# A change to a kernel

A Trainium2 kernel in raw Bass. Each change is traced through the code before it is run; then its result is given, and at the end why.

## The inputs

From the reference program:

~~~python
D_MODEL = 1024
BATCH = 1
SEQ = 512
DEPTH = 1
GRID_W = 64
CTX_LEN = 256
D_A = D_MODEL
HEAD_A = 64
H_A = D_A // HEAD_A
R_W = 64
R_A = 64
R_G = 128
SHIFT_W = 3
GN_EPS = 64e-5
D_B = D_MODEL
CHUNK = 128
G_B = 8
C_B = D_B // G_B
N_EXP = 16
CAP_FACTOR = 2
D_FF = 2 * D_MODEL
N_RWKV = 3 * D_A + 2 * R_W + 2 * R_A + R_G
N_IN = N_RWKV + 2 * D_B + 2 * D_MODEL
ALPHA = (2 * DEPTH) ** 0.25
BETA = (8 * DEPTH) ** -0.25
LN_EPS = 1e-5
_first_inputs = first_inputs
_narrow_inputs = first_inputs
DEPTH_2 = 2
N_EVEN = (DEPTH_2 + 1) // 2
N_ODD = DEPTH_2 // 2
EPS = 1e-6
DA_HEADS = 4
DA_HEAD_DIM = 64
DA_WIDTH = DA_HEADS * 2 * DA_HEAD_DIM
Q_BLOCK = 128
T5_BUCKETS = 32
T5_MAX_DIST = 128
LRU_WIDTH = D_MODEL // 2
LRU_BLOCKS = 8
LRU_BLOCK = LRU_WIDTH // LRU_BLOCKS
CONV_W = 4
CONV_PAD = (2, 1)
LRU_C = 8.0
EVEN_IN = 4 * DA_WIDTH + 2 * LRU_WIDTH
EVEN_MIX = DA_WIDTH + LRU_WIDTH
NA_HEADS = 16
NA_HEAD_DIM = 64
NA_WIDTH = NA_HEADS * NA_HEAD_DIM
NA_WIN_R = 8
NA_WIN_C = 16
def setup_inputs(seed=0):
    out = dict(first_inputs(seed))
    for name, value in second_inputs(seed + 1).items():
        if name != "x":
            out[name + "_2"] = value
    return out
def setup_inputs(seed=0):
    import zlib
    import numpy as np
    out = dict(_drawn_inputs(seed))
    spreads = {}
    factors = {'ada_b_2': 6.959,
     'norm_g_2': 8.0,
     'final_g_2': 8.519,
     't5_table_2': 8.0,
     'da_lam_2': 8.0,
     'da_subln_g_2': 8.0,
     'lru_conv_b_2': 8.0,
     'lru_w_a_2': 3.358,
     'lru_b_a_2': 47.69,
     'lru_b_x_2': 8.0,
     'na_rpb_2': 8.0}
    for name, (base, spread) in spreads.items():
        noise = np.random.default_rng([zlib.crc32(name.encode()), seed]).standard_normal(out[name].shape)
        drawn = base * np.exp(spread * noise) if base else spread * noise
        out[name] = __import__('jax').numpy.asarray(drawn.astype(out[name].dtype))
    for name, factor in factors.items():
        out[name] = (out[name] * factor).astype(out[name].dtype)
    return out
~~~

## The kernel

This version passes the check below. Parts that the changes do not touch are left out, as marked.

~~~python
from contextlib import ExitStack
import concourse.bass as bass
import numpy as np
from concourse import mybir
F32 = mybir.dt.float32
ALU = mybir.AluOpType
ACT = mybir.ActivationFunctionType
AX = mybir.AxisListType
P = 128
T, TC, D = 512, 256, 1024
TA = T + TC
KT = D // P
# ... lines 13 to 31 left out
class Core:
    def __init__(self, nc, A, stack):
        self.nc, self.A, self.stack = nc, A, stack
        self.bank = [stack.enter_context(nc.psum_tensor(f"bank{i}", [P, 512], F32)) for i in range(8)]
        self.ident = self.sb("ident", [P, P])
# ... lines 37 to 48 left out
    def sb(self, name, shape, stack=None):
        return (stack or self.stack).enter_context(self.nc.sbuf_tensor(name, shape, F32))
# ... lines 51 to 55 left out
class Conditioning:
    W = 512
    def __init__(self, k, s, name, chunks, ring, row_banks, mod_bank):
        self.k, self.chunks, self.ring, self.row_banks = k, chunks, ring, row_banks
# ... lines 60 to 62 left out
        self.w_in = [k.sem(f"{name}_w{i}") for i in range(len(ring))]
        self.used, self.row_moved, self.turned, self.added = (k.sem(f"{name}_{x}") for x in "used row_moved turned added".split())
    def load(self, sp, i):
        R, (w, c) = len(self.ring), self.chunks[i]
        if i >= R:
            sp.wait_ge(self.used, i - R + 1)
        sp.dma_start(self.ring[i % R].rearrange("p (j n) -> p j n", j=KT),
                     w.rearrange("(p j) n -> p j n", j=KT)[:, :, c:c + self.W]).then_inc(self.w_in[i % R], 16)
    def product(self, pe, i):
        k, R = self.k, len(self.ring)
        pe.wait_ge(self.w_in[i % R], 16 * (i // R + 1))
        if i >= 2:
            pe.wait_ge(self.row_moved, i - 1)
        w = self.ring[i % R].rearrange("p (j n) -> p j n", j=KT)
        for j in range(KT):
            g = 32 * (j % 4)
            last = pe.matmul(k.bank[self.row_banks[i % 2]][g:g + 32, :], k.sT[:, j, :], w[:, j, :],
                             start=(j < 4), stop=(j >= 4), skip_group_check=True)
        last.then_inc(self.used, 1)
        if i:
            self.to_channels(pe, i - 1)
    def to_channels(self, pe, i):
        pe.wait_ge(self.row_moved, i + 1)
        for f in range(self.W // P):
            for g in range(0, P, 32):
                last = pe.matmul(self.out[g:g + 32, i * self.W // P + f, :], self.row[:, i % 2, f * P + g:f * P + g + 32], self.k.sel[:],
                                 start=True, stop=True, skip_group_check=True)
        last.then_inc(self.turned, 1)
    def move_row(self, act, i):
        act.wait_ge(self.used, i + 1)
        if i >= 2:
            act.wait_ge(self.turned, i - 1)
        act.activation(self.row[:, i % 2, :], self.k.bank[self.row_banks[i % 2]][:], ACT.Copy).then_inc(self.row_moved, 1)
    def add_bias(self, dve, chunks, at, bias):
        per = self.W // P
        n = len(chunks) * per
# ... lines 99 to 104 stand in the diff
        self.k, self.chunks = k, chunks
        per = self.W // P
        self.out = bank[:, 0:per * len(chunks)]
        self.w = k.sb("ws_w", [P, 2, KT // 2, self.W], s)
        self.sums = loose.rearrange("p (a n) -> p a n", a=self.SUMS)
        self.half_in = [k.sem(f"ws_half_in{h}") for h in range(2)]
        self.half_read = [k.sem(f"ws_half_read{h}") for h in range(2)]
        self.summed, self.turned, self.added, self.steps = (k.sem("ws_" + x) for x in "summed turned added steps".split())
        self.own = None
    def load(self, sp, i):
        w, c, _ = self.chunks[i]
        rows = w.rearrange("(p h j) n -> p h j n", h=2, j=KT // 2)
        for h in range(2):
            if i:
                sp.wait_ge(self.half_read[h], i)
            sp.dma_start(self.w[:, h], rows[:, h, :, c:c + self.W]).then_inc(self.half_in[h], 16)
    def weigh(self, dve, i):
        own = self.own = self.own or Steps(dve, self.steps)
        _, _, which = self.chunks[i]
        acc = self.sums[:, i % self.SUMS, :]
        if i >= self.SUMS:
            dve.wait_ge(self.turned, i - self.SUMS + 1)
        for j in range(KT):
            h = j // (KT // 2)
            if j % (KT // 2) == 0:
                dve.wait_ge(self.half_in[h], 16 * (i + 1))
            w, factor = self.w[:, h, j % (KT // 2), :], self.k.sT[:, j, which:which + 1]
            if j == 0:
                own.last(dve.tensor_scalar(acc, w, factor, None, ALU.mult))
            elif j < KT - 1:
                own.last(dve.scalar_tensor_tensor(acc, w, factor, acc, ALU.mult, ALU.add))
            else:
                dve.scalar_tensor_tensor(acc, w, factor, acc, ALU.mult, ALU.add).then_inc(self.summed, 1)
            if j == KT // 2 - 1:
                dve.sem_inc(self.half_read[0], 1)
        dve.wait_ge(self.summed, i + 1)
        dve.sem_inc(self.half_read[1], 1)
    def to_channels(self, pe, i):
        pe.wait_ge(self.summed, i + 1)
        per = self.W // P
        for f in range(per):
            for g in range(4):
                c = slice(32 * g, 32 * g + 32)
                last = pe.matmul(self.out[c, i * per + f:i * per + f + 1], self.sums[:, i % self.SUMS, f * P + 32 * g:f * P + 32 * g + 32],
                                 self.k.ones[:, 0:1], start=True, stop=True, skip_group_check=True)
        last.then_inc(self.turned, 1)
    def add_bias(self, dve, chunks, at, bias):
        per, which = self.W // P, self.chunks[chunks[0]][2]
        n, lo = len(chunks) * per, chunks[0] * per
# ... lines 154 to 156 left out
def stage_modulated_norm(k, hT, w_low, low_loaded, masks, sc):
# ... lines 158 to 160 left out
    S = {n: k.sem("n1_" + n) for n in names}
    own_d, own_p = k.sem("n1_dve"), k.sem("n1_pool")
    with ExitStack() as s, nc.Block() as block:
# ... lines 164 to 180 left out
        cond = Conditioning(k, s, "c1", [(A["ada_w"][0], c) for c in range(0, 2 * D, 512)], [r[:] for r in ring], (5, 6), 0)
        chunks = range(len(cond.chunks))
# ... lines 183 to 187 left out
        ROWS_BANK, TURN_BANK = 7, (1, 2, 3, 4)
        @block.sync
        def _(sp):
# ... lines 191 to 194 left out
            cond.load(sp, 0)
            cond.load(sp, 1)
            for dst, src in small:
                sp.dma_start(dst, src).then_inc(S["rows_in"], 16)
            cond.load(sp, 2)
            cond.load(sp, 3)
# ... lines 201 to 203 left out
        def _(pool):
            own = Steps(pool, own_p)
            pool.memset(k.sT[:], 0.0).then_inc(S["pad_made"], 1)
            pool.memset(k.ident[:], 0.0).then_inc(k.ident_made, 1)
            pool.memset(k.ones[:], 1.0).then_inc(k.ident_made, 1)
            pool.wait_ge(k.ident_made, 2)
            pool.affine_select(out=k.ident[:], in_=k.ident[:], compare_op=ALU.not_equal, fill=1.0, base=0,
# ... lines 211 to 218 left out
        def _(act):
# ... lines 220 to 234 left out
            cond.move_row(act, 0)
# ... lines 236 to 241 left out
            cond.move_row(act, 1)
            evict(3)
            evict(4)
            cond.move_row(act, 2)
            evict(5)
            cond.move_row(act, 3)
        @block.vector
        def _(dve):
# ... lines 250 to 257 left out
            own.then(dve.scalar_tensor_tensor(masks["center"][:], k.head_ones[:], -1.0 / HEAD, k.ident[:], ALU.mult, ALU.add))
            own.then(dve.tensor_tensor(masks["id64"][:], k.ident[:, 0:HEAD], k.ident[:, HEAD:P], ALU.add))
# ... lines 260 to 274 left out
            normalise(1)
            sums(3)
            normalise(2)
            sums(4)
            normalise(3)
            sums(5)
            normalise(4)
            normalise(5)
            dve.wait_ge(S["rows_turned"], 2)
            own.then(dve.tensor_copy(k.cols1[:], k.bank[ROWS_BANK][:, 0:112]))
            own.then(dve.tensor_copy(k.cols2[:], k.bank[ROWS_BANK][:, 112:182]))
            own.settle()
            cond.add_bias(dve, chunks, 0, 0)
            dve.wait_ge(cond.added, 1)
            dve.tensor_scalar(sc[:], k.mod[:, KT:2 * KT, :], 1.0, None, ALU.add).then_inc(S["scaled"], 1)
        @block.tensor
        def _(pe):
            def turn(t):
                pe.wait_ge(S["normed"], t + 1)
                for half in range(2):
                    n = 2 * t + half
                    if n >= 4:
                        pe.wait_ge(S["evicted"], n - 3)
                    for j in range(4):
                        c = (4 * half + j) * P
                        last = pe.transpose(k.bank[TURN_BANK[n % 4]][:, j * P:j * P + P], xt[:, t, c:c + P], k.ident[:])
                    last.then_inc(S["turned"], 1)
            pe.wait_ge(k.ident_made, 3)
            pe.wait_ge(S["c_silu"], 1)
            pe.wait_ge(S["sel_made"], 1)
            cond.product(pe, 0)
            turn(0)
            turn(1)
            cond.product(pe, 1)
            turn(2)
            turn(3)
# ... lines 311 to 321 stand in the diff
    own.settle()
    for dst, z, n in parts:
        own.then(dve.scalar_tensor_tensor(dst[:, 1:n], z[:, 0:n - 1], w[0], dst[:, 1:n], ALU.mult, ALU.add))
    own.settle()
    for dst, z, n in parts:
        own.then(dve.scalar_tensor_tensor(dst[:, 0:n - 1], z[:, 1:n], w[2], dst[:, 0:n - 1], ALU.mult, ALU.add))
    own.settle()
MERGE_V = N_RWKV + D
STEPS = TA // HEAD
CTX_STEPS = TC // HEAD
LEVELS = 5
MASK_COPIES = 3
def scan_masks(k, s):
    return dict(
        part=k.sb("m_part", [P, 2, 2, 2, HEAD], s),
        pair=k.sb("m_pair", [P, HEAD], s),
        level=k.sb("m_level", [P, LEVELS, HEAD], s),
        id64=k.sb("m_id64", [P, HEAD], s),
        center=k.sb("m_center", [P, P], s),
        made=k.sem("masks_made"),
        copied=k.sem("masks_copied"),
    )
def make_scan_masks(pool, own, m):
    lower = slice(0, HEAD)
    own.then(pool.memset(m["pair"][lower, :], 0.0))
    own.then(pool.memset(m["part"][lower], 1.0))
    own.then(pool.memset(m["level"][lower], 0.0))
    own.settle()
    for l in range(LEVELS):
        b = 2 << l
        v = m["level"][lower, l, :].rearrange("p (n e i) -> p n e i", e=2, i=b)
        own.then(pool.memset(v[:, :, 0, :], 1.0))
    own.settle()
    def keep(view, base, pattern, mult, fill=0.0, op=ALU.is_ge):
        return own.then(pool.affine_select(out=view, in_=view, compare_op=op, fill=fill, base=base,
                                           pattern=pattern, channel_multiplier=mult))
# ... lines 358 to 409 left out
def stage_scan(k, hT, w_low, low_loaded, th, da, sg, ya, spare, m, first_chunk, first_loaded, loose, h_scale):
    nc, A = k.nc, k.A
    bank = k.bank
# ... lines 413 to 416 left out
    S = {n: k.sem("scan_" + n) for n in names}
# ... lines 418 to 423 left out
    with ExitStack() as s:
# ... lines 425 to 455 left out
        flat = spare[:].rearrange("p n c -> p (n c)")
# ... lines 457 to 505 left out
        def _(pe):
            mm = pe.matmul
            def turn_params(j):
                if live(j):
                    pe.wait_ge(S["p_loaded"], 160 * (j + 1))
                    o = sc.take(pe, "par", j)
                    sc.fill(pe.transpose(o[:, 0:18], prow[:], k.ident[0:18, 0:18]), "par", j)
# ... lines 513 to 556 left out
            def squares(j):
# ... lines 558 to 561 left out
                for t in range(NT):
                    for g in range(0, P, 32):
                        last = mm(o[g:g + 32, 2 * t:2 * t + 2], sqj[:, t * P + g:t * P + g + 32], k.head_ones[:, ::HEAD],
                                  start=True, stop=True, skip_group_check=True)
                sc.fill(last, "ks", j)
            def spread_inverse(j):
# ... lines 568 to 570 left out
                for i in range(2):
                    o = sc.take(pe, "inverse", j, i)
                    for t in range(4 * i, min(4 * i + 4, NT)):
                        last = pe.transpose(o[:, (t - 4 * i) * P:(t - 4 * i + 1) * P], sqj[:, t * P:t * P + P], k.ident[:])
# ... lines 575 to 704 left out
            def right_part(j, n, i, d):
# ... lines 706 to 708 left out
                for h, c in zip(H, O):
                    last = mm(RIGHT[c, cs(d)], left[h], right[h], start=(i == d == 0), stop=(i == 1 or n == 0), skip_group_check=True)
# ... lines 711 to 735 left out
            def solve(j, n):
# ... lines 737 to 741 left out
                for d in range(2):
                    for h, c in zip(H, O):
                        last = mm(RU[h, cs(2 + d)], XT[c, n // 4, n % 4 * 2 + d, :], rn[c, d, :], start=(n == STEPS - 1 and d == 0), stop=True, skip_group_check=True)
# ... lines 745 to 753 left out
            def carry(j, n, d):
                for h in H:
                    mm(DZ[h, cs(d)], tokK[h, n, d, :], tokV[h, n, d, :], start=(d == 0), stop=False, skip_group_check=True)
            def read_out(j, n):
# ... lines 758 to 762 left out
                if n < STEPS - 1:
                    for d in range(2):
                        for h in H:
                            last = mm(DZ[h, cs(d)], tokB[h, n, d, :], U[h, d, :], start=False, stop=True, skip_group_check=True)
# ... lines 767 to 772 left out
            def read_values(j, n, d, i):
# ... lines 774 to 777 left out
                for h in H:
                    last = mm(Y[h, cs(t)], left[h], right[h], start=(n == CTX_STEPS and d == 0 and i == 0), stop=(i == 2), skip_group_check=True)
# ... lines 780 to 790 left out
            def variance(j):
# ... lines 792 to 795 left out
                for t in range(NX):
                    for g in range(0, P, 32):
                        last = mm(o[g:g + 32, 2 * t:2 * t + 2], ysq[:, t * P + g:t * P + g + 32], k.head_ones[:, ::HEAD],
                                  start=True, stop=True, skip_group_check=True)
                sc.fill(last, "var", j)
            def spread_rstd(j):
# ... lines 802 to 805 left out
                for t in range(NX):
                    last = pe.transpose(o[:, t * P:t * P + P], ysq[:, t * P:t * P + P], k.ident[:])
# ... lines 808 to 969 left out
        def _(sp):
# ... lines 971 to 1020 left out
        def _(act):
# ... lines 1022 to 1090 left out
            def widen(j):
                if live(j):
                    act.wait_ge(S["ss_inv"], j + 1)
                    f(sqj.rearrange("p (n c) -> p n c", c=HEAD), length[:].rearrange("p t h -> p (t h)").unsqueeze(2).to_broadcast([P, 2 * NT, HEAD]),
# ... lines 1095 to 1134 left out
            def beside(j, at):
# ... lines 1136 to 1174 left out
                if at == (1, 4, 1):
                    x0(j, 2)
                    widen(b)
                    if j == KT - 1:
# ... lines 1179 to 1182 left out
                        f(spare[:, t, 0:512], bank[o][:], ACT.Copy).then_inc(S["ahead_moved"], 1)
# ... lines 1184 to 1201 left out
            def widen_rstd(j):
                if live(j):
                    act.wait_ge(S["rstd_done"], j + 1)
                    f(ysq[:].rearrange("p (n c) -> p n c", c=HEAD), rstd[:].unsqueeze(2).to_broadcast([P, 2 * NX, HEAD]),
# ... lines 1206 to 1241 left out
        def _(pool):
# ... lines 1243 to 1248 left out
            def xt0(j, g):
# ... lines 1250 to 1253 left out
                wide = lambda v: v.unsqueeze(1).to_broadcast([P, 8, HEAD])
# ... lines 1255 to 1312 left out
        def _(dve):
# ... lines 1314 to 1316 left out
            def mask(j, g, l):
                if live(j):
                    dve.wait_ge(S["prod"], level_no(j, g, l))
                    tt(pm[:], INV[:].rearrange("p (q t) -> p q t", q=8), m["level"][:, l, :].unsqueeze(1).to_broadcast([P, 8, HEAD]),
# ... lines 1321 to 1332 left out
            def state(j, n):
                if live(j) and n < STEPS - 1:
                    scale = lambda n: g2[:, j % 2, :, n:n + 1].to_broadcast([P, 2, HEAD])
# ... lines 1336 to 1581 left out
def stage_merge(k, hT, ya, x1, retired, first_chunk, first_loaded, ring1, u, ys, gates, xn, aff, ring, w_in_ex, loose):
    nc, A = k.nc, k.A
    bank = k.bank
# ... lines 1585 to 1589 left out
    made_ahead = [t for t, _ in AHEAD]
# ... lines 1591 to 1605 left out
    ADA = [(A["ada_w"][0], c, 0) for c in range(2 * D, 6 * D, 512)]
# ... lines 1607 to 1615 left out
    S = {n: k.sem("mg_" + n) for n in names}
    w_loaded = [first_loaded, k.sem("mg_w1"), k.sem("mg_w2")]
    own_d = k.sem("mg_dve")
    with ExitStack() as s, nc.Block() as block:
# ... lines 1620 to 1636 left out
        cond = WeighedSums(k, s, ADA, bank[6], loose)
# ... lines 1638 to 1643 left out
        def _(pool):
            nc._clear_and_free_semaphores(pool, retired)
        @block.sync
        def _(sp):
            for c, src in enumerate(chunks):
                if c in (1, 2):
                    sp.dma_start(slots[c][:], src.rearrange("(j p) n -> p j n", p=P)).then_inc(w_loaded[c], 16)
                if c == 1:
                    cond.load(sp, 0)
# ... lines 1653 to 1659 left out
                for n in CONDS_LOADED_BEHIND.get(c, ()):
                    if n:
                        cond.load(sp, n)
# ... lines 1663 to 1677 left out
        def _(pe):
            mm = pe.matmul
            def turn(t):
# ... lines 1681 to 1686 left out
                for half in range(2):
                    for j in range(4):
                        c = (4 * half + j) * P
                        last = pe.transpose(bank[TURN[half]][:, j * P:j * P + P], xn[:, t, c:c + P], k.ident[:])
                    last.then_inc(S["turned"], 1)
            def logits(t):
# ... lines 1693 to 1695 left out
                for j in range(KT):
                    for g in range(0, P, 32):
                        last = mm(bank[LOGITS][g:g + 32, t * N_EXP:t * N_EXP + N_EXP], tokens_turned[:, j, t * P + g:t * P + g + 32],
                                  router[:, j, :], start=(j == 0), stop=(j == KT - 1), skip_group_check=True)
                last.then_inc(S["logits"], 1)
            for i, (kind, n, c) in enumerate(outs):
                if (kind, n) == ("u", 0):
                    pe.wait_ge(S["sgu_in"], 64)
                    for half in range(2):
                        for g in range(4):
                            last = pe.transpose(bank[7 - 2 * half][:, g * P:g * P + P], sw[:, 4 * half + g, :], k.ident[:])
# ... lines 1707 to 1726 left out
                        pe.wait_ge(S["v_normed"], NX)
                    for t in range(NX):
                        last = mm(o[:, t * P:t * P + P], v[:, t, n * P:n * P + P], swT[:, n, :], start=True, stop=True)
                elif kind in ("a", "b"):
                    if kind == "b" and n == 0:
                        pe.wait_ge(S["moved_dve"], nth[at["mix", 7]])
                        pe.wait_ge(S["sc2_made"], 1)
                        for r in range(4):
                            for j in range(4):
                                channel = 4 * (r % 2) + j
                                column = k.mod[:, 3 * KT + channel, 0:1] if r // 2 else sc2[:, channel:channel + 1]
                                last = mm(bank[4 + r][:, j * P:j * P + P], column.to_broadcast([P, P]), k.ident[:], start=True, stop=True)
                            last.then_inc(S["rows_mm"], 1)
                    if kind == "b" and n == 2:
                        pe.wait_ge(S["diag_made"], KT)
                        pe.wait_ge(S["rows_moved"], 4)
                        for h in range(2):
                            for j in range(4):
                                last = mm(bank[7 - 2 * h][:, j * P:j * P + P], k.ones[:], diag[:, 4 * h + j, :], start=True, stop=True)
                            last.then_inc(S["row_mm"], 1)
                    src = ya if kind == "a" else ys
                    for j in range(KT):
                        last = mm(o, w[:, j, f], src[:, j, :], start=(j == 0), stop=(j == KT - 1))
                else:
                    if n == 0:
                        pe.wait_ge(S["moved_dve"], nth[at["b", 6]])
                    for j in range(KT):
                        if n == 0 and j == KT - 1:
                            pe.wait_ge(S["moved_dve"], nth[at["b", 7]])
                        last = mm(o, u[:, j, f], w[:, j, :], start=(j == 0), stop=(j == KT - 1))
                last.then_inc(S["made"], 1)
                for q in conds_turned.get(i, ()):
                    cond.to_channels(pe, q)
                if kind == "y":
                    h, t = n // NX, n % NX
                    if h == 0 and t >= 2:
# ... lines 1763 to 1771 stand in the diff
                if mover[i] != "act":
                    continue
                act.wait_ge(S["made"], i + 1)
                if kind == "v":
                    dst, fn = v[:, n % NX, n // NX * 512:n // NX * 512 + 512], ACT.Gelu
                elif kind == "u":
                    dst, fn = u[:, n, :], ACT.Gelu
                else:
                    dst, fn = gates[:, n, :], ACT.Sigmoid
                    if n == 0:
                        act.wait_ge(S["w_turned"], 2)
                if i == 0:
                    src = dst
                elif i < len(AHEAD):
                    src = bank[AHEAD[i][1]][:]
                else:
                    src = bank[i % NB][:]
                act.activation(dst, src, fn).then_inc(S["moved_act"], 1)
                if (kind, n) == ("u", 7):
                    act.wait_ge(S["stats"], NX + 1)
                    act.activation(rs[:], mv[:, :, 1], ACT.Sqrt, bias=eps[:, 0:1]).then_inc(S["std"], 1)
            for r in range(4):
                act.wait_ge(S["rows_mm"], r + 1)
                act.activation(rows[:, r // 2, 512 * (r % 2):512 * (r % 2) + 512], bank[4 + r][:], ACT.Copy).then_inc(S["rows_moved"], 1)
            def deviation(t):
                act.wait_ge(S["l_stats"], t + 1)
                act.activation(rs[:, t:t + 1], mv[:, t, 1:2], ACT.Sqrt, bias=eps[:, 0:1]).then_inc(S["l_std"], 1)
            def routed_deviation(t):
                act.wait_ge(S["r_stats"], t + 1)
                act.activation(rs2[:, t:t + 1], mv2[:, t, 1:2], ACT.Sqrt, bias=eps[:, 0:1]).then_inc(S["r_std"], 1)
            def move_turned(t, halves):
                for half in halves:
                    act.wait_ge(S["turned"], 2 * t + half + 1)
                    act.activation(tokens_turned[:, 4 * half:4 * half + 4, t * P:t * P + P],
                                   bank[TURN[half]][:].rearrange("p (j t) -> p j t", j=4), ACT.Copy).then_inc(S["turn_moved"], 1)
# ... lines 1807 to 1816 left out
        def _(dve):
            own = Steps(dve, own_d)
            dve.memset(eps[:], LN_EPS).then_inc(S["stats"], 1)
            for n in (*conds_after[1], *conds_after[2]):
                cond.weigh(dve, n)
# ... lines 1822 to 1845 left out
            for n in (*conds_after[3], *conds_after[4]):
                cond.weigh(dve, n)
            norm(v, range(NX), 1, S["v_normed"])
            for n in (*conds_after[5], *conds_after[6], *conds_after[7]):
                cond.weigh(dve, n)
            cond.add_bias(dve, FIRST, 2 * KT, 2 * KT)
            cond.add_bias(dve, SECOND, 6 * KT, 8 * KT)
            dve.wait_ge(cond.added, 1)
            dve.tensor_scalar(sc2[:], k.mod[:, 4 * KT:5 * KT, 0], 1.0, None, ALU.add).then_inc(S["sc2_made"], 1)
            for j in range(KT):
                dve.tensor_scalar(diag[:, j, :], k.ident[:], k.mod[:, 2 * KT + j, 0:1], None, ALU.mult).then_inc(S["diag_made"], 1)
# ... lines 1857 to 1874 left out
            for i, (kind, n, _) in enumerate(outs):
# ... lines 1876 to 1886 left out
                if kind == "mix":
                    dve.wait_ge(S["moved_act"], 16)
                    by_chunk = lambda view: view.rearrange("p (n t) -> p n t", n=NX)
                    own.last(dve.tensor_tensor(by_chunk(ys[:, n, :]), by_chunk(o), gate_bias[:, n:n + 1, :].to_broadcast([P, NX, P]), ALU.add))
# ... lines 1891 to 1916 left out
            dve.tensor_tensor(aff[:], logits, top[:].unsqueeze(2).to_broadcast([P, NX, N_EXP]), ALU.subtract).then_inc(S["shifted"], 1)
            dve.wait_ge(S["e_done"], NX)
            own.last(dve.reciprocal(total[:], total[:]))
            own.last(dve.tensor_tensor(aff[:], aff[:], total[:].unsqueeze(2).to_broadcast([P, NX, N_EXP]), ALU.mult))
# ... lines 1921 to 1943 left out
def stage_experts(k, x1, xn, aff, ring, w_in, ev_w, ev_loaded, even_counters):
    nc, A, bank = k.nc, k.A, k.bank
# ... lines 1946 to 1949 left out
    S = {n: k.sem("ex_" + n) for n in names}
    own_d, own_p = k.sem("ex_dve"), k.sem("ex_pool")
    chunks = expert_chunks(A)
    with ExitStack() as s, nc.Block() as block:
# ... lines 1954 to 1983 left out
        def _(sp):
# ... lines 1985 to 1999 left out
        def _(pool):
# ... lines 2001 to 2008 left out
        def _(pe):
            mm = pe.matmul
            def turn_affinities(q):
                for e in range(2):
                    for n in range(NX):
                        last = pe.transpose(bank[rows_bank(q, e)][:, n * P:n * P + P],
                                            aff[:, n, 2 * q + e:2 * q + e + 1].to_broadcast([P, P]), k.ident[:])
                    last.then_inc(S["rows_turned"], 1)
            def gain_rows():
              for h in range(2):
                for j in range(4):
                    last = mm(bank[6 + h][:, j * P:j * P + P], k.mod[:, 5 * KT + 4 * h + j, 0:1].to_broadcast([P, P]), k.ident[:],
                              start=True, stop=True)
                last.then_inc(S["row_mm"], 1)
            def both(q, i, outs, lhs, width, first, last):
# ... lines 2024 to 2027 left out
                for j in range(len(lhs)):
                    for c, out in enumerate(outs):
                        for e in range(2):
                            a = slice(HEAD * e, HEAD * e + HEAD)
                            w = ring[(nth + e) % RING].rearrange("p (j c) -> p j c", c=width)
                            r[e] = mm(out[a, :], lhs[j][:, a], w[:, j, 512 * c:512 * c + 512], start=(first and j == 0),
                                      stop=(last and j == len(lhs) - 1), skip_group_check=True)
                for e in range(2):
                    r[e].then_inc(S["used"], 1)
            def gather(q, half):
                if half == 0:
                    pe.wait_ge(S["placed"], 2 * q + 1)
                for j in range(4):
                    t = 4 * half + j
                    ch = slice(2 * P * (t // 2) + t % 2, 2 * P * (t // 2 + 1), 2)
                    for n in range(NX):
                        r = mm(bank[gather_bank(q, half)][:, j * P:j * P + P], xn[:, n, ch], place[:, n].rearrange("p e c -> p (e c)"),
                               start=(n == 0), stop=(n == NX - 1))
                r.then_inc(S["gathered"], 1)
            def turn_places(q):
                pe.wait_ge(S["placed"], 2 * q + 2)
                for n in range(NX):
                    r = pe.transpose(bank[places_bank(q)][:, n * P:n * P + P], gplace[:, n].rearrange("p e c -> p (e c)"), k.ident[:])
                r.then_inc(S["turned_p"], 1)
            def turn_hidden(q, f):
                pe.wait_ge(S["hid_made"], q * NF + f + 1)
                for i in range(4):
                    r = pe.transpose(bank[TURN[f]][:, i * P:i * P + P], hid[:, f, i::4], k.ident[:])
                r.then_inc(S["hid_turned"], 1)
            def scatter(q, o):
                if o == 0:
                    pe.wait_ge(S["y_moved"], 2 * q + 2)
                    pe.wait_ge(S["place_moved"], q + 1)
                n, h = o // 2, o % 2
                if q < PAIRS - 1 and o >= 2:
                    pe.wait_ge(S["added"], q * 8 + o - 1)
                if q == PAIRS - 1 and o >= 6:
                    pe.wait_ge(S["added"], q * 8 + o - 5)
                mm(bank[scatter_bank(q, o)][:], gplaceT[:, q % 2, n * P:n * P + P], y[:, 512 * h:512 * h + 512],
# ... lines 2067 to 2072 stand in the diff
                if q:
                    pe.wait_ge(S["gx_moved"], 2 * q + 2)
                    pe.wait_ge(S["hidT_made"], q * NF)
                else:
                    pe.wait_ge(S["gx_moved"], 1)
                for a in range(4):
                    if q == 0 and a == 2:
                        pe.wait_ge(S["place_moved"], 1)
                        gather(0, 1)
                        pe.wait_ge(S["gx_moved"], 2)
                    if q == 0 and a == 3:
                        pe.wait_ge(S["ranked"], 2)
                        gain_rows()
                    both(q, 2 * a, [bank[f] for f in range(NF)], [xe[:, 2 * a + j, :] for j in range(2)], D_FF, a == 0, a == 3)
                    if q:
                        scatter(q - 1, 2 * a)
                        scatter(q - 1, 2 * a + 1)
                if q:
                    pe.wait_ge(S["added"], q * 8)
                else:
                    pe.wait_ge(S["row_moved"], 2)
                for a in range(4):
                    both(q, 8 + 2 * a, [bank[4 + f] for f in range(NF)], [xe[:, 2 * a + j, :] for j in range(2)], D_FF, a == 0, a == 3)
                pe.wait_ge(S["silu_done"], q * NF + NF)
                more = q < PAIRS - 1
                if more:
                    gather(q + 1, 0)
                turn_hidden(q, 0)
                if more:
                    gather(q + 1, 1)
                    turn_places(q + 1)
                for f in range(NF):
                    if f < NF - 1:
                        if f == 0 and more:
                            pe.wait_ge(S["place_moved"], q + 2)
                        if f == 1 and more:
                            pe.wait_ge(S["gx_moved"], 2 * q + 3)
                        if f == 2 and more:
                            pe.wait_ge(S["gx_moved"], 2 * q + 4)
                        turn_hidden(q, f + 1)
                    pe.wait_ge(S["hidT_made"], q * NF + f + 1)
                    if f == 0:
                        pe.wait_ge(S["hid_made"], q * NF + 2)
                    if f == 1 and q < PAIRS - 2:
                        pe.wait_ge(S["hid_made"], q * NF + NF)
                        turn_affinities(q + 2)
                    both(q, 16 + 2 * f, [bank[4], bank[5]], [hidT[:, 4 * f + t, :] for t in range(4)], D, f == 0, f == NF - 1)
# ... lines 2120 to 2125 stand in the diff
                for j in range(KT):
                    pe.transpose(bank[j][:, t * P:t * P + P], xn[:, t, j * P:j * P + P], k.ident[:])
        @block.scalar
        def _(act):
            def gathered(q):
                for half in range(2):
                    act.wait_ge(S["gathered"], 2 * q + half + 1)
                    act.activation(xe[:, 4 * half:4 * half + 4, :].rearrange("p a c -> p (a c)"), bank[gather_bank(q, half)][:],
                                   ACT.Copy).then_inc(S["gx_moved"], 1)
            def turned(q, f):
                act.wait_ge(S["hid_turned"], q * NF + f + 1)
                act.activation(hidT[:, 4 * f:4 * f + 4, :].rearrange("p a c -> p (a c)"), bank[TURN[f]][:],
                               ACT.Copy).then_inc(S["hidT_made"], 1)
            gathered(0)
            for q in range(PAIRS):
                act.wait_ge(S["used"], q * CHUNKS + 8)
                if q:
                    act.wait_ge(S["hid_turned"], q * NF)
                for f in range(NF):
                    act.activation(hid[:, f, :], bank[f][:], ACT.Silu).then_inc(S["silu_done"], 1)
                if q < PAIRS - 1:
                    act.wait_ge(S["gathered"], 2 * q + 3)
                    act.activation(xe[:, 0:4, :].rearrange("p a c -> p (a c)"), bank[gather_bank(q + 1, 0)][:], ACT.Copy).then_inc(S["gx_moved"], 1)
                turned(q, 0)
                if q < PAIRS - 1:
                    act.wait_ge(S["gathered"], 2 * q + 4)
                    act.activation(xe[:, 4:8, :].rearrange("p a c -> p (a c)"), bank[gather_bank(q + 1, 1)][:], ACT.Copy).then_inc(S["gx_moved"], 1)
                for f in range(1, NF):
                    turned(q, f)
            def deviation(t):
                act.wait_ge(S["stats"], 2 + t + 1)
                act.activation(rs[:, t:t + 1], mv[:, t, 1:2], ACT.Sqrt, bias=eps[:, 0:1]).then_inc(S["std"], 1)
            def root_of_square(t):
                act.wait_ge(S["normed"], t + 1)
                act.activation(xn[:, t, :], x1[:, t, :], ACT.Square, accum_out=ss[:, t:t + 1]).then_inc(S["square"], 1)
                act.wait_ge(S["square"], t + 1)
# ... lines 2162 to 2178 left out
        def _(dve):
# ... lines 2180 to 2209 left out
            def places(q):
                if q:
                    dve.wait_ge(S["gathered"], 2 * q)
                dve.tensor_tensor(place[:], iota[:].unsqueeze(1).unsqueeze(1).to_broadcast(every),
                                  rank[:].unsqueeze(3).to_broadcast(every), ALU.is_equal).then_inc(S["placed"], 1)
# ... lines 2215 to 2217 left out
                dve.tensor_tensor(gplace[:], place[:], mine[:].unsqueeze(3).to_broadcast(every), ALU.mult).then_inc(S["placed"], 1)
# ... lines 2219 to 2298 left out
def stage_even_mixer(k, hT, mixT, w, w_loaded, retired, x, ahead, S):
    nc, A, bank = k.nc, k.A, k.bank
# ... lines 2301 to 2306 left out
    OUT_BANK = (0, 1, 6, 7, 2, 3, 0, 1)
    READY, AFTER_B, AFTER_A = (0, 1, 2, 4, 5, 6), 7, 3
    OWN_D, OWN_P = 27, 3
    W = T + 2 + 1
# ... lines 2311 to 2313 left out
    with ExitStack() as s, nc.Block() as block:
# ... lines 2315 to 2357 left out
        def _(sp):
# ... lines 2359 to 2385 left out
        def _(pool):
# ... lines 2387 to 2392 left out
            for b in range(16):
                lo, hi = starts[b], starts[b + 1] - 1
                own.then(pool.tensor_copy(rows[:, T - 1 + lo:T + hi], tab[:, b:b + 1].to_broadcast([DA_HEADS, hi - lo + 1])))
                lo = max(lo, 1)
                if hi >= lo:
                    own.then(pool.tensor_copy(rows[:, T - 1 - hi:T - lo], tab[:, 16 + b:17 + b].to_broadcast([DA_HEADS, hi - lo + 1])))
# ... lines 2399 to 2405 left out
            with pool.Fori(0, 4) as j:
# ... lines 2407 to 2414 left out
                own.last(pool.tensor_tensor(u[:], gate[:, 2:4, :], xc[:].unsqueeze(1).to_broadcast([P, 2, T]), ALU.mult))
# ... lines 2416 to 2419 left out
        def _(pe):
            mm = pe.matmul
            def project(t, turn, half):
# ... lines 2423 to 2430 left out
                for i in range(4 * half, 4 * half + 4):
                    if turn == 0 and isinstance(t, int) and t == 0:
                        pe.wait_ge(E["h_odd" if i % 2 else "h_even"], i // 2 + 1)
                    if c == 2:
                        for n in range(NX):
                            last = mm(o[:, n * P:n * P + P], hT[:, i, n * P:n * P + P], w[:, c, i, :],
                                      start=(i == 0 and n == 0), stop=(i == KT - 1), skip_group_check=True)
# ... lines 2438 to 2448 left out
            def turn(j, n):
# ... lines 2450 to 2454 left out
                for c in range(NX):
                    last = pe.transpose(bank[4][:, c * P:c * P + P], attn[:, n % 2, c * P:c * P + P], k.ident[:])
# ... lines 2457 to 2473 left out
            def output(i, channels):
                t, h = i // 2, i % 2
                for j in channels:
                    last = mm(bank[OUT_BANK[i]][:], mixT[:, j, t * P:t * P + P], out_w[:, h, j, :], start=(j == READY[0]), stop=(j == AFTER_A))
# ... lines 2478 to 2488 left out
            def step(j, more):
                halves = [(i, h) for i in range(6) for h in range(2)]
                points = list(range(12))
                def go_on(n):
                    for _ in range(n):
# ... lines 2494 to 2520 left out
                for n in range(NX):
                    last = pe.transpose(bank[4][:, n * P:n * P + P], o[:, n, :], k.ident[:])
                last.then_inc(S["o_turned"], 1)
            for i in range(6):
                for half in range(2):
                    project(0, i, half)
                if i == 1:
                    for h in range(2):
                        for j in range(4):
                            last = mm(bank[2 + h][:, j * P:j * P + P], k.mod[:, OUT_ROW + 4 * h + j, 2:3].to_broadcast([P, P]), k.ident[:],
                                      start=True, stop=True)
                        last.then_inc(E["row_mm"], 1)
            pe.wait_ge(E["row_moved"], 2)
            score(0, 0)
            with pe.Fori(0, DA_HEADS - 1) as j:
                step(j, True)
            step(DA_HEADS - 1, False)
            def turn_rows(t):
                pe.wait_ge(E["normed"], t + 1)
                if t:
                    pe.wait_ge(E["moved_a"], 4 * t)
                    pe.wait_ge(E["moved_d"], 4 * t)
                for half in range(2):
                    for j in range(4):
                        c = (4 * half + j) * P
                        last = pe.transpose(bank[4 + half][:, j * P:j * P + P], xn[:, t, c:c + P], k.ident[:])
                    last.then_inc(E["turned"], 1)
            pe.wait_ge(S["scored"], 1 + DA_HEADS * 8)
            output(4, (*READY, AFTER_B))
            pe.wait_ge(S["a_mixed"], 1 + DA_HEADS)
            for i in range(5):
                output(i, (AFTER_A,)).then_inc(E["made"], 1)
            output(5, (*READY, AFTER_B, AFTER_A)).then_inc(E["made"], 1)
            turn_rows(0)
            pe.wait_ge(E["gated"], 1)
            output(6, (*READY, AFTER_B, AFTER_A)).then_inc(E["made"], 1)
            turn_rows(1)
            pe.wait_ge(E["gated"], 2)
            output(7, (*READY, AFTER_B, AFTER_A)).then_inc(E["made"], 1)
            turn_rows(2)
            pe.wait_ge(E["gated"], 4)
            for h in range(2):
# ... lines 2563 to 2568 stand in the diff
            for j in range(0, KT, 2):
                f(hT[:, j, :], bank[j][:], ACT.Identity, scale=k.rms_gain[:, j:j + 1], bias=k.mod[:, 48 + j, 2:3]).then_inc(E["h_even"], 1)
            act.wait_ge(S["prep"], 1 + 1)
            f(lam2[:], lam2[:], ACT.Exp).then_inc(S["small_in"], 1)
            act.wait_ge(S["prep"], 1 + 2)
            f(sp_t[:, 1, :], sp_t[:, 0, :], ACT.Exp, scale=-1.0).then_inc(S["small_in"], 1)
            act.wait_ge(S["prep"], 1 + 3)
            f(sp_t[:, 3, :], sp_t[:, 2, :], ACT.Ln).then_inc(S["small_in"], 1)
            act.wait_ge(S["zeroed"], 1 + 3)
            def move_xb(t):
                act.wait_ge(S["proj"], 1 + t * 6 + 1)
                act.wait_ge(S["conv_done"], 1 + t)
                f(xp[:, 2:2 + T], bank[0][:], ACT.Copy).then_inc(S["xb_moved"], 1)
            def move_gb(t):
                act.wait_ge(S["proj"], 1 + t * 6 + 2)
                f(mixT[:, DA_HEADS + t, :], bank[1][:], ACT.Silu).then_inc(S["gb_moved"], 1)
            def move_ga(t):
                act.wait_ge(S["proj"], 1 + t * 6 + 3)
                f(mixT[:, t, :], bank[0][:], ACT.Silu).then_inc(S["ga_moved"], 1)
            def gates(j):
                act.wait_ge(S["u_done"], 1 + j)
                act.wait_ge(S["b_mixed"], 1 + j)
                for g in range(4):
                    act.wait_ge(S["gate_mm"], 1 + j * 4 + g + 1)
                    f(gate[:, g, :], bank[6 + g % 2][:], ACT.Sigmoid, bias=cols[:, 5 + g:6 + g]).then_inc(S["gates_done"], 1)
                act.wait_ge(S["gates_done"], 1 + j * 4 + 4)
                for d in range(2):
                    f(a[:, d, :], gate[:, d, :], ACT.Exp, scale=cols[:, 9 + d:10 + d]).then_inc(S["a_done"], 1)
                for d in range(2):
                    f(th[:, d, :], gate[:, d, :], ACT.Tanh, scale=cposj[:, d:d + 1]).then_inc(S["tanh_done"], 1)
            def weigh(j, n):
                act.wait_ge(S["top_done"], 1 + j * 4 + n + 1)
                for m in range(2):
                    f(l[:, n % 2, m, :], l[:, n % 2, m, :], ACT.Exp, bias=top[:, n % 2, m:m + 1],
                      accum_out=total[:, n % 2, m:m + 1]).then_inc(S["e_done"], 1)
            def moved(j, n):
# ... lines 2605 to 2660 left out
        def _(dve):
# ... lines 2662 to 2770 left out
            def add_output(i):
                t, c = i // 2, slice(512 * (i % 2), 512 * (i % 2) + 512)
                dve.wait_ge(E["made"], i + 1)
                tt(gated[:, i % 2, :], bank[OUT_BANK[i]][:], row[:, i % 2, :], ALU.mult).then_inc(E["gated"], 1)
# ... lines 2775 to 2810 left out
def stage_odd_mixer(k, hT, mixT, w, w_loaded, x, out, S):
    nc, A, bank = k.nc, k.A, k.bank
# ... lines 2813 to 2817 left out
    OUT_BANK = (2, 3, 0, 1, 4, 5, 6, 7)
# ... lines 2819 to 2822 left out
    W = 2 * COLS
# ... lines 2824 to 2832 left out
    with ExitStack() as s, nc.Block() as block:
# ... lines 2834 to 2854 left out
        def _(sp):
# ... lines 2856 to 2886 left out
        def _(pool):
# ... lines 2888 to 2901 left out
            def add_mask(p):
                for h in range(2):
                    near = bias[:, p, h, ::-1, ::-1].rearrange("p r (b c) -> p b r c", c=KEY_COLS)
                    for f, (lo, hi) in enumerate(((1, 4), (0, 4), (0, 3))):
                        wide = [P, hi - lo, ROWS, KEY_COLS]
                        away = mask[:, f, :].rearrange("p (b c) -> p b c", c=KEY_COLS)[:, lo:hi].unsqueeze(2).to_broadcast(wide)
# ... lines 2908 to 2918 left out
        def _(pe):
            mm = pe.matmul
            def project(j, i, half):
# ... lines 2922 to 2930 left out
                for t in range(4 * half, 4 * half + 4):
                    if i == 2:
                        for n in range(NX):
                            at = (2 * n - 1) * KEY_BLOCK
                            tokens = hT[:, t, at:at + P] if n else outer[:, t].rearrange("p b c -> p (b c)")
                            last = mm(o[:, n * P:n * P + P], tokens, w[:, i, t, :],
                                      start=(t == 0 and n == 0), stop=(t == KT - 1), skip_group_check=True)
# ... lines 2938 to 2948 left out
            def turn(j, n):
                for h in range(2):
                    pe.wait_ge(S["p_done"], 1 + j * 8 + 2 * n + h + 1)
                    pe.wait_ge(S["pT_moved"], 1 + j * 8 + 2 * max(n - 1, 0) + (h + 1 if n else 0))
                    for c, (at, size, _, half) in enumerate(CHUNKS[n]):
                        o, keys = bank[4 + h][rows_of(half), c * P:c * P + P], l[:, n % 2, h, at:at + size]
                        if half is None:
                            last = pe.transpose(o, keys, k.ident[:])
                        else:
                            last = mm(o, keys, k.ident[:], start=True, stop=True)
                    last.then_inc(S["turned"], 1)
            def values(j, p, n):
# ... lines 2961 to 2964 left out
                for c, (_, _, tile, half) in enumerate(CHUNKS[n]):
                    for h in range(2):
                        e = slice(HEAD * h, HEAD * h + HEAD)
                        last = mm(bank[6 + n % 2][e, 0:P], v[rows_of(half), p, tile, e], pT[rows_of(half), n % 2, h, c * P:c * P + P],
                                  start=(c == 0), stop=(c == 1), skip_group_check=True)
                last.then_inc(S["pv"], 1)
            def output(i, channels):
                t, h = i // 2, i % 2
                for j in channels:
                    last = mm(bank[OUT_BANK[i]][:], mixT[:, j, t * P:t * P + P], out_w[:, h, j, :], start=(j == 0), stop=(j == LAST))
# ... lines 2975 to 3020 left out
        def _(act):
# ... lines 3022 to 3079 left out
        def _(dve):
# ... lines 3081 to 3145 left out
            def add_output(i):
                t, c = i // 2, slice(512 * (i % 2), 512 * (i % 2) + 512)
                dve.wait_ge(E["made"], i + 1)
                tt(gated[:, i % 2, :], bank[OUT_BANK[i]][:], row[:, i % 2, :], ALU.mult).then_inc(E["gated"], 1)
# ... lines 3150 to 3213 left out
_OUTS = [((1, 512, 1024), "float32")]
def kernel(**inputs):
# ... lines 3216 to 3219 left out
    for name, value in inputs.items():
        a = np.ascontiguousarray(value)
        arrays[f"in_{name}_dram"] = a
        args[name] = nc.dram_tensor(f"in_{name}_dram", a.shape, mybir.dt.from_np(a.dtype), kind="ExternalInput").ap()
    shape, dtype = _OUTS[0]
    out = nc.dram_tensor("out_0_dram", shape, mybir.dt.from_np(np.dtype(dtype)), kind="ExternalOutput").ap()
# ... lines 3226 to 3228 left out
~~~

## The check

Each version is built for the chip and then run in the instruction-level simulator with its race detector on. The run must end, and the outputs must be finite and agree with the reference within bounds. A version can fail by a data race, a semaphore race, a deadlock, NaN or inf, wrong values, a read of memory that it has not written, or a refusal by the build. The simulator fills memory that was never written with NaN and refuses most reads of bytes that still belong to an earlier tile.

## Change 1, to the kernel above

~~~diff
--- before.py
+++ after.py
@@ -99,6 +99,11 @@
         dve.wait_ge(self.turned, chunks[-1] + 1)
         dve.tensor_tensor(self.k.mod[:, at:at + n, :], self.out[:, chunks[0] * per:chunks[0] * per + n, :],
                           self.k.cols1[:, bias:bias + n].unsqueeze(2).to_broadcast([P, n, 3]), ALU.add).then_inc(self.added, 1)
+def idle_products(pe, k, o, n):
+    per = o.shape[1] // P
+    for _ in range(n):
+        pe.matmul(o.rearrange("p (a c) -> p a c", a=per), k.ident[:], k.ident[:].unsqueeze(1).to_broadcast([P, per, P]),
+                  start=True, stop=True, skip_group_check=True)
 class WeighedSums:
     W, SUMS = 512, 4
     def __init__(self, k, s, chunks, bank, loose):
@@ -311,11 +316,15 @@
             pe.wait_ge(S["rows_in"], 16 * len(small))
             pe.transpose(k.bank[ROWS_BANK][:, 0:112], rows1[:], k.ident[0:112, 0:112]).then_inc(S["rows_turned"], 1)
             pe.transpose(k.bank[ROWS_BANK][:, 112:182], rows2[:], k.ident[0:70, 0:70]).then_inc(S["rows_turned"], 1)
+            spare = k.bank[ROWS_BANK][:, 2 * P:4 * P]
+            idle_products(pe, k, spare, 6)
             cond.product(pe, 2)
             turn(4)
             turn(5)
+            idle_products(pe, k, spare, 9)
             cond.product(pe, 3)
             cond.to_channels(pe, chunks[-1])
+            idle_products(pe, k, spare, 12)
 def shifted(own, dve, parts, w):
     for dst, z, n in parts:
         own.then(dve.tensor_scalar(dst, z, w[1], None, ALU.mult))
@@ -1763,9 +1772,12 @@
                         logits(t - 2)
                     if h == 1 and t >= 1:
                         turn(t - 1)
+            idle_products(pe, k, bank[6][:], 6)
             logits(NX - 2)
+            idle_products(pe, k, bank[6][:], 11)
             turn(NX - 1)
             logits(NX - 1)
+            idle_products(pe, k, bank[6][:], 4)
         @block.scalar
         def _(act):
             for i, (kind, n, _) in enumerate(outs):
@@ -2067,6 +2079,7 @@
                    start=True, stop=True).then_inc(S["scattered"], 1)
             turn_affinities(0)
             turn_affinities(1)
+            idle_products(pe, k, bank[3][:], 17)
             gather(0, 0)
             turn_places(0)
             for q in range(PAIRS):
@@ -2120,6 +2133,7 @@
             for o in range(8):
                 scatter(PAIRS - 1, o)
             for t in range(NX):
+                idle_products(pe, k, bank[5][:, 3 * P:4 * P], (72, 28, 12, 12)[t])
                 pe.wait_ge(S["xn_made"], t + 1)
                 if t == 0:
                     pe.wait_ge(S["added"], PAIRS * 8)
@@ -2563,6 +2577,7 @@
                 for j in range(4):
                     mm(bank[6 + h][:, j * P:j * P + P], k.mod[:, ODD_OUT_ROW + 4 * h + j, 2:3].to_broadcast([P, P]), k.ident[:], start=True, stop=True)
             turn_rows(3)
+            idle_products(pe, k, bank[OUT_BANK[0]][:], 3)
         @block.scalar
         def _(act):
             f = act.activation
~~~

### Trace

**Step 1. Inventory.**
- Hunk 1 adds `idle_products(pe, k, o, n)`: n matmuls of `k.ident` by a broadcast `k.ident` into PSUM view `o`, all `start=True`, with no increment and no wait.
- Hunk 2 (`stage_modulated_norm`): 6, 9 and 12 products into bank 7, columns 256:512.
- Hunk 3 (`stage_merge`): 6, 11 and 4 products into all of bank 6, around the last `logits` and `turn`.
- Hunk 4 (`stage_experts`, start): 17 products into all of bank 3.
- Hunk 5 (`stage_experts`, tail): 72, 28, 12 and 12 products into bank 5, columns 384:512.
- Hunk 6 (`stage_even_mixer`, tail): 3 products into `bank[OUT_BANK[0]]`, which is bank 0.

**Step 2. Is the new instruction legal?** For bank 7, `o` is [128, 256] and per = 2. Output and moving operand are both [128, 2, 128], 256 columns. For a full bank, per = 4 gives 512 fp32 columns, exactly 2 KiB. For 384:512, per = 1. The stationary operand is 128×128 and both inputs are SBUF fp32. The step-0 middle dimension is on the free side, so the partition still comes from dim 0. No output crosses a bank.

**Step 3. Is `ident` written first?** In stage one PE passes `pe.wait_ge(k.ident_made, 3)` before any product. Later stages already feed `k.ident` to transposes. The idle products only read it, and their values are finite.

**Step 4. Do they disturb counts?** No `then_inc` is attached and no wait is removed. The existing increments stay on the same matmuls, so no semaphore value changes and no new waiting cycle can arise.

**Step 5. Stage one, bank 7 bytes.** The row transposes write columns 0:112 and 112:182. Idle products write 256:512. DVE reads `[:, 0:112]` and `[:, 112:182]` after `S["rows_turned"]` reaches 2. The byte ranges are disjoint (182 ≤ 256). `start=True` clears bits over the bank and not data, and nothing accumulates in bank 7, so `cols1` and `cols2` keep their values. The turns use banks 1 to 4 and the products rows 5 and 6; `mod_bank` is 0.

**Step 6. Stage one, same bank at the same time?** DVE copies bank 7 after `normalise(5)`. PE passes `normed >= 6` in `turn(5)`, issues eight transposes, then nine idle products. No semaphore makes those products follow the DVE copies. The first six may also run beside the copies if DVE is already waiting on `rows_turned`. The Trainium skill's PSUM page says two engines in one bank × quadrant collide even at disjoint columns. On silicon this is therefore a true exposure. Whether it fails the check depends on whether unordered same-bank access alone is a fault there.

**Step 7. Does the passing kernel hold a comparable pair?** In `stage_merge`, DVE runs its last `cond.weigh`, then `cond.add_bias(dve, FIRST, ...)`, which reads low columns of bank 6. PE's `to_channels` for the last chunk starts on `summed`, raised by that last weigh, and writes other columns of bank 6. `sc2` and `diag` need mod 2·KT to 5·KT after `added` = 1, so FIRST holds the early chunks and SECOND the later ones. The wait inside `WeighedSums.add_bias` is left out. The sibling in `Conditioning` waits only for `chunks[-1] + 1`. If the hidden one does the same, an unordered pair at disjoint columns of one bank already passes. This is support for byte-level ordering, not proof.

**Step 8. Would the two overlap in time in stage one?** For the nine products, the transposes of `turn(5)` stand between the common signal and the first idle write, while DVE has two copies of 112 and 70 columns. That makes an actual overlap unlikely. For the first six it depends on when the small row loads land against `normalise(5)`. Six tiles still have to be normalised, and some of the load lines are left out. The question stays open as a residual risk.

**Step 9. Merge, bank 6.** `NB`, `TURN` and `LOGITS` are left out. Bank 6 is printed as the home of `cond`, and as r = 2 in `bank[4 + r]`. The ACT read of the latter is closed by `pe.wait_ge(S["rows_moved"], 4)` at ("b", 2). The row matmuls of that step go to banks 7 and 5. The `cond` sums were consumed before this: `sc2_made` follows both `add_bias` calls in DVE issue order. `dve.wait_ge(cond.added, 1)` covers only one; bank 6 was already overwritten at ("b", 0), behind PE's wait for `sc2_made`. No printed line has the y tail using bank 6.

**Step 10. Experts start, bank 3.** `rows_bank`, `gather_bank` and `places_bank` are not printed. `gain_rows` waits for `ranked` 2 before writing 6 and 7, so pair 1's rows fit there. If bank 3 were one of pair 0's row banks, the idle products would overwrite rows DVE still reads. No printed line places them there, so no fault can be asserted.

**Step 11. Experts tail, bank 5.** Banks 4 and 5 held y. `scatter(q, 0)` waits `y_moved >= 2 * q + 2`, so those reads are over. The last pair's scatter reuses banks from o = 6 (`added >= q * 8 + 1`), so it rotates six banks; 0 to 3, 6 and 7 fit, though the map is unprinted. At t = 0, 1, 2 the transposes write bank 5 at 0:128, 128:256, 256:384. The idle products touch only 384:512, and the t = 3 transpose overwrites that region after the last twelve. The normalised columns survive intact.

**Step 12. Even tail, bank 0.** `OUT_BANK` gives bank 0 to outputs 0 and 6. `turn_rows(3)` waits `normed >= 4`, and token tile 3 is built from outputs 6 and 7, so DVE's `gated` read of bank 0 has finished. The preserved row matmuls are in banks 6 and 7, and the turned rows in 4 and 5. Bank 0 is dead there.

**Step 13. Weighing.** No value, count or shape fault appears. The riskiest access is the idle write to bank 7 beside DVE's copies. The slice `2 * P:4 * P` closes the byte overlap, and the bank-sharing exposure remains. The hidden bank maps in merge and experts come second. The forecast is a pass, with a data race as the likeliest alternative.

Verdict before the run: it passes the check (chance of passing: 77 in 100).

### Result

The version failed with a data race.

~~~text
PsumBankConflict: PSUM bank conflict (core 0): DVE READ(bank7) and the earlier PE WRITE(bank7) both use PSUM bank 7, partitions 0-31, and nothing orders them: the earlier instruction is PE instruction #72 and engine DVE is only synchronized with PE instructions through #66.
Prior Instruction I-353 :  PE Matmult out=[dt.float32@bank7_set+256:[[512, 128], [1, 256]]] in=[dt.float32@ident_set:[[128, 128], [0, 2], [1, 128]], dt.float32@ident_set:[[128, 128], [1, 128]]] start_tensor_calc=True stop_tensor_calc=True tile_size=(128, 128) tile_position=(0, 0) 
Current Instruction I-258 : DVE TensorCopy wait:S[n1_rows_turned]>=2 out=[dt.float32@cols1_set:[[112, 128], [1, 112]]] in=[dt.float32@bank7_set:[[512, 128], [1, 112]]]  update:S[n1_dve]++1
~~~

## Trying a fix

Step 6 found this: the message's PE instruction #72 writes the `spare` columns from 256 of bank 7, while DVE's `cols1` copy, ordered only through PE #66, reads the same bank. The products need a bank whose earlier reader PE has already awaited: `cond.row_banks`.

~~~diff
--- before.py
+++ after.py
@@ -317,13 +317,13 @@
             pe.transpose(k.bank[ROWS_BANK][:, 0:112], rows1[:], k.ident[0:112, 0:112]).then_inc(S["rows_turned"], 1)
             pe.transpose(k.bank[ROWS_BANK][:, 112:182], rows2[:], k.ident[0:70, 0:70]).then_inc(S["rows_turned"], 1)
-            spare = k.bank[ROWS_BANK][:, 2 * P:4 * P]
-            idle_products(pe, k, spare, 6)
+            spare = [k.bank[b][:, 2 * P:4 * P] for b in cond.row_banks]
+            idle_products(pe, k, spare[0], 6)
             cond.product(pe, 2)
             turn(4)
             turn(5)
-            idle_products(pe, k, spare, 9)
+            idle_products(pe, k, spare[1], 9)
             cond.product(pe, 3)
             cond.to_channels(pe, chunks[-1])
-            idle_products(pe, k, spare, 12)
+            idle_products(pe, k, spare[0], 12)
 def shifted(own, dve, parts, w):
     for dst, z, n in parts:
~~~

Six products enter bank 5 after `to_channels` waited for `row_moved` 1, nine enter bank 6 after 2, and twelve enter bank 5 after 4. Products 2 and 3 then restart and overwrite their banks before ACT reads them, gated by `used`. No count or space changes. Bank 7 keeps only the transposes. The main risk is a second conflict, so far hidden, in merge or experts, whose bank maps are partly left out. Chance of passing: 83 in 100.

The patched version passed the check.

The run confirms that the race is gone and that no second fault shows in the simulator; the patched version was not run on a chip. The patch cures the fault by using banks whose ACT reads PE has already awaited, and it adds no waits. Parts of the ACT and DVE code of this stage are left out, so that no other access there uses banks 5 and 6 rests on the passing run and not on printed lines. Every idle product is kept, in number and width. The products in merge, experts and the even tail, where bank maps are partly left out, were not tested alone.

## Why change 1 failed

The deciding rule goes by bank and partitions, not bytes: the message states it, and the Trainium skill's PSUM page gives the same bank × quadrant rule. Before the change, PE made no write to bank 7 in this stage after the second row transpose, so `S["rows_turned"]` was enough.

A chip can be harmed: accesses overlapping in time raise `PSUM_COLLISION` and can return wrong data, even at disjoint columns.

The trace in hindsight. Step 6 found the exact pair but left it undecided: "Whether it fails the check depends on whether unordered same-bank access alone is a fault there." It had itself cited the bank × quadrant rule, under which disjoint columns are no defence.

Step 7 went wrong by building support for byte-level ordering on an assumed wait inside `WeighedSums.add_bias`. Step 8 substituted likely timing for order; transposes between a signal and a write do not make the write wait for DVE. Its remark on the first six products that "Six tiles still have to be normalised" is also wrong at that point: `turn(3)` has already waited for `normed` 4, so at most two tiles remain. Step 13 rightly said that the bank-sharing exposure remains, yet it still forecast a pass.

The nine products have the same missing order against the copies, and the twelve likely do too; the patched version moves both. Steps 9 and 10 raised hidden bank maps in merge and experts. The patched version keeps those products and passed, so the simulator found no fault there.

To carry over. When an access to a PSUM bank is added, filler matmuls included, find the waits and program order that order it against every other engine's access to that bank and quadrant; disjoint columns or likely timing do not replace it.
